# A change to a kernel

A Trainium2 kernel in raw Bass. Each change is traced through the code before it is run; then its result is given, and at the end why.

## The inputs

From the reference program:

~~~python
D_MODEL = 1024
BATCH = 1
SEQ = 256
DEPTH = 2
HEAD_DIM = 64
MIX_WIDTH = D_MODEL
A_HEADS = 4
DIFF_QK_DIM = HEAD_DIM // 2
DIFF_V_DIM = HEAD_DIM
B_HEADS = 6
C_HEADS = 6
DILATED_PATTERNS = ((128, 1), (512, 4), (2048, 16))
Q_BLOCK = 128
ROPE_THETA = 10000.0
D_FF = 2816
CONV_WIDTH = 3
NORM_EPS = 1e-6
SUBLN_EPS = 1e-5
FORGET_BIAS_INIT = 4.0
A_Q = A_HEADS * 2 * DIFF_QK_DIM
A_K = A_HEADS * 2 * DIFF_QK_DIM
A_V = A_HEADS * DIFF_V_DIM
B_W = B_HEADS * HEAD_DIM
C_W = C_HEADS * HEAD_DIM
IN_COLS = A_Q + A_K + A_V + 3 * B_W + 3 * C_W + C_HEADS
GRID_W = 64
EPS = 1e-6
NA_HEADS = 6
NA_WIN_H = 8
NA_WIN_W = 16
A_WIDTH = NA_HEADS * HEAD_DIM
MLA_HEADS = 6
MLA_Q_RANK = 256
MLA_KV_RANK = 128
MLA_NOPE = 64
MLA_ROPE = 32
MLA_QK = MLA_NOPE + MLA_ROPE
MLA_V = 64
B_WIDTH = MLA_HEADS * MLA_V
CONV_GROUPS = 4
CONV_CH = CONV_GROUPS * HEAD_DIM
CONV_W = 3
C_WIDTH = CONV_CH
D_MIX = A_WIDTH + B_WIDTH + C_WIDTH
IN_COLS_2 = sum(IN_SIZES)
N_EXPERTS = 16
EXPERT_FF = 1024
def setup_inputs(seed=0):
    out = dict(first_inputs(seed))
    for name, value in second_inputs(seed + 1).items():
        if name != "x":
            out[name + "_2"] = value
    return out
def setup_inputs(seed=0):
    import zlib
    import numpy as np
    out = dict(_drawn_inputs(seed))
    spreads = {}
    factors = {'g_attn': 3.952,
     'diff_lambda': 3.565,
     'subln_g': 5.825,
     'g_mlp': 3.276,
     'conv_b': 4.23,
     'q_norm_a_2': 3.117,
     'k_norm_a_2': 3.32,
     'cq_norm_2': 3.652,
     'q_norm_b_2': 3.806,
     'k_norm_b_2': 3.653,
     'b_router_2': 8.0}
    for name, (base, spread) in spreads.items():
        noise = np.random.default_rng([zlib.crc32(name.encode()), seed]).standard_normal(out[name].shape)
        drawn = base * np.exp(spread * noise) if base else spread * noise
        out[name] = jnp.asarray(drawn.astype(out[name].dtype))
    for name, factor in factors.items():
        out[name] = (out[name] * factor).astype(out[name].dtype)
    return out
~~~

## The kernel

This version passes the check below. Parts that the changes do not touch are left out, as marked.

~~~python
import math
import numpy as np
import concourse.bass as bass
from concourse import mybir
from contextlib import ExitStack
F32 = mybir.dt.float32
ALU = mybir.AluOpType
ACT = mybir.ActivationFunctionType
AX = mybir.AxisListType
P = 128
T = 256
NC_ = T // P
D = 1024
KD = D // P
DEPTH = 2
N = 512
# ... lines 17 to 19 left out
DFF = 2816
FCH = DFF // P
UPT = FCH // 2
# ... lines 23 to 28 left out
NEG = -1.0e30
B1_Q = {"A": 0, "B": 768, "C": 1920}
B1_K = {"A": 256, "B": 1152, "C": 2304}
B1_V = {"A": 512, "B": 1536, "C": 2688}
QA2, KA2, VA2, HC2, BC2, CC2, CQ2, CKV2, KR2 = 0, 384, 768, 1152, 1408, 1664, 1920, 2176, 2304
CAUSAL_KEYS = ((0, P), (P, T))
ALL_KEYS = ((0, T), (T, T))
SLOTS = 6
TILE = 4096
IN1_ORDER = (0, 1, 2, 3, 4, 5)
LAST_IN = 5
# ... lines 40 to 46 stand in the diff
MOD_BANK = 2
DOWN_BANK = {1: 5, 6: 7, 5: 6, 2: 4, 3: 0, 7: 3, 4: 1}
DOWN_FIRST = (1, 6, 5, 7, 2, 3, 4)
DOWN_NEXT = (1, 2, 6, 5, 7, 3, 4)
DOWN_LAST = (1, 6, 5, 3, 2, 7, 4)
DOWN_SUMS = (0, 1, 2, 3, 5, 4)
DOWN_TAIL = (3, 5, 4)
IN_STEPS = ((1, 0), (2, 0), (1, 1), (2, 1), (6, 0), (7, 0), (5, 0), (3, 0), (4, 0), (6, 1), (7, 1), (5, 1), (3, 1), (4, 1),
            (1, 2), (2, 2), (6, 2), (7, 2), (5, 2), (3, 2), (4, 2))
IN_SUMS = (("t2", 0), ("s1", 0), ("s2", 0), ("t1", 0), ("s3", 0), ("s4", 0), ("t4", 0), ("t3", 1), ("t2", 1), ("t1", 1), ("t4", 1),
           ("t3", 2), ("t2", 2), ("t1", 2), ("t4", 2))
IN_READS = ((2, 0), (6, 0), (7, 0), (2, 1), (5, 0), (3, 0), (4, 0), (6, 1), (7, 1), (5, 1), (3, 1), (4, 1),
            (2, 2), (6, 2), (7, 2), (5, 2), (3, 2), (4, 2))
IN_NEEDS = {1: (), 2: (), 6: ("s2", "t2"), 7: ("s3", "t3"), 5: ("s1", "t1"), 3: ("s4",), 4: ("t4",)}
UP_STEPS = (1, 2, 6, 7, 5, 3, 4)
UP_BANK = {1: 5, 2: 7, 6: 6, 7: 4, 5: 3, 3: 0, 4: 1}
# ... lines 63 to 74 stand in the diff
def _b1_tiles():
    tiles = MODS_FIRST[:]
    for l in range(DEPTH):
        for i, j in enumerate(IN1_ORDER):
            tiles.append((l, "in", j))
            if l == 0 and i in MOD_AT:
                tiles += [(0, "mod", q) for q in MOD_AT[i]]
        tiles += [(MODS[l][q][0], "mod", MODS[l][q][1]) for q in FOLD_AFTER[l].get(("in", LAST_IN), ())]
        tiles.append((l, "out", 0))
        for t in [(l, "out", 1)] + [(l, "up", j) for j in range(UPT)] + [(l, "down", j) for j in range(NDOWN)]:
            tiles.append(t)
            tiles += [(MODS[l][q][0], "mod", MODS[l][q][1]) for q in FOLD_AFTER[l].get(t[1:], ())]
    return tiles
NDOWN = (FCH + 3) // 4
# ... lines 89 to 116 left out
UP_SEVEN = [UPT - UP_WHOLE[l] for l in range(DEPTH)]
def _tab():
    at = 0
# ... lines 120 to 142 left out
NFG = DEPTH * KD * CH + 32 - CH
PAIRS1 = [("A", i) for i in range(AH)] + [("B", i) for i in range(BH // 2)] + [("C", i) for i in range(CH // 2)]
NP1 = len(PAIRS1)
FIRST_C = PAIRS1.index(("C", 0))
OUT_BANK = {(0, 0): 4, (0, 1): 2, (1, 0): 1, (1, 1): 3}
SCALED = 2 * (NP1 - AH) - 1
QK_BLOCK = {"A": (0, 2), "B": (4, 7), "C": (10, 13)}
MAPS2 = NAH + MLH
MIXED = ((0, 384), (HC2, 256), (CQ2, 384))
NEAR = ((0, 0, 0), (1, 1, 128), (2, 2, 256), (6, 3, HC2), (7, 7, HC2 + 128))
# ... lines 153 to 159 stand in the diff
    "b1_cumsum_ready": 2, "b1_weighted": AH + 1, "b1_probsT_by_dve": NP1 - AH, "b1_dots_or_rden": 1 + SCALED, "b1_lambda_exps": 1,
    "b1_diff_sumsq": AH, "b1_diff_rstd": 1, "b1_diff_ready": 1,
    "b1_heads_flipped": 1, "b1_heads_by_dve": 1, "b1_heads_by_act": 1,
    "b1_conv_done": UPT, "b1_up_by_act": (len(UP_ACTS[0]), len(UP_ACTS[1])), "b1_product_ready": UPT,
}
B2_COUNT = {
    "b2_bias_loaded": 16 * 16, "b2_latent_done": 8, "b2_latent_by_act": 4, "b2_latent_by_dve": 4,
    "b2_block_flipped": 5, "b2_block_ready": 5, "b2_x_flipped": 8, "b2_x_by_act": 4, "b2_x_by_dve": 4,
    "b2_out_flipped": 5, "b2_out_by_act": 3, "b2_out_by_dve": 2, "b2_out_done": 6,
    "b2_mix_sumsq": 4, "b2_mix_mean": 2, "b2_mix_rstd": 2,
# ... lines 170 to 181 left out
}
G_COUNT = {
    "g_dve_step": 4, "g_act_step": 3, "g_chosen": 2, "g_weighted": 1, "g_rows_done": 4, "g_rows_by_dve": 3,
    "g_rows_by_act": 1, "g_weights_flipped": 1, "g_weights_ready": 1, "g_gate_silu": 2,
    "g_hidden_flipped": 2, "g_result_by_act": 1, "g_result_by_dve": 1,
    "g_scatter_done": 4, "g_scatter_added": 4,
}
NORMS1 = 2 * DEPTH
STREAM_COUNT = {
    "b1_sumsq": 4 * NORMS1, "b1_normed": 2 * NORMS1, "b1_stream_flipped": 4 * NORMS1, "b1_stream_by_act": 8 * NORMS1,
# ... lines 192 to 198 stand in the diff
}
COUNTS = {**B1_COUNT, **STREAM_COUNT, **B2_COUNT, **G_COUNT, **SHARED_COUNT}
HEAD_LOADED = ("head_or_row_loaded", "head_or_left_loaded", "head_loaded")
ONCE = ("cols_loaded", "x_loaded", "first_tab_loaded", *HEAD_LOADED, "rows_loaded", "gate_bias", "csil", "rpb_loaded",
        "rpb_copied", "router_loaded", "pads_cleared", "fin_gain", "fin_sumsq", "fin_mean", "fin_rstd", "fin_scaled", "out_stored")
MISCOUNT = []
class Count:
    def __init__(self, sems, turn, counts, step, block=0):
        self.sems, self.turn, self.counts, self.step, self.block = sems, turn, counts, step, block
        self.sent, self.last = {}, None
    def at(self, name, k):
        if self.turn is None:
            return self.sems[name], k
        per = self.counts[name]
        if name in SHARED_COUNT:
            return self.sems[name], sum(per[:self.turn + self.block]) + k
        return self.sems[name], (sum(per[:self.turn]) if isinstance(per, tuple) else self.turn * per) + k
    def up(self, name=None):
# ... lines 217 to 220 left out
    def own(self):
        return self.at(*self.last)
# ... lines 223 to 228 left out
def two_blocks(nc, a, out):
    ctx = ExitStack()
    with ctx:
# ... lines 232 to 244 left out
        wide = sb("wide", [P, 6160])
        extra = sb("extra", [P, 10240])
# ... lines 247 to 251 left out
        pT = spare[:, 1536:2560].rearrange("p (a n) -> p a n", a=2)
        sc = sb("sc", [P, 768])
        ps = [ctx.enter_context(nc.psum_tensor(f"ps{i}", [P, N], F32)) for i in range(8)]
        small = {}
        at = [0]
# ... lines 257 to 312 left out
        causal, mult = tb("causal"), tb("mult")
        h8 = hT[:, :].rearrange("p (k t) -> p k t", k=KD)
        xn = wide[:, 0:2048].rearrange("p (c d) -> p c d", c=2)
        proj1 = wide[:, 0:2 * IN1].rearrange("p (c n) -> p c n", c=2)
        proj2 = wide[:, 0:2 * IN2].rearrange("p (c n) -> p c n", c=2)
        prod = wide[:, 0:FCH * T].rearrange("p (f t) -> p f t", f=FCH)
# ... lines 319 to 332 left out
        vb = wide[:, 4672:5440].rearrange("p (c h d) -> p c h d", c=2, h=MLH)
        cv2 = wide[:, 5440:5952].rearrange("p (c n) -> p c n", c=2)
        xk = wide[:, 0:2048].rearrange("p (c k q) -> p c k q", c=2, k=KD)
        spill = pT[:, :, :].rearrange("p a n -> p (a n)")
        rl = sm[:, 1, 0:256].rearrange("p (c t) -> p c t", c=2)
        squares = sm[:, :, :].rearrange("p a n -> p (a n)")
        xsT = wide[:, 2048:3072].rearrange("p (k s) -> p k s", k=KD)
        hid = wide[:, 3072:4096]
        hidT = wide[:, 2048:3072].rearrange("p (e k s) -> p e k s", e=EG, k=KD)
        ysb = wide[:, 3072:4096]
        once = (extra[:, 8192:10240], wide[:, 4096:6144], hT[:, 0:2048], spare[:, 768:2816])
# ... lines 344 to 347 left out
        rsel = pT[:, 0, 0:256]
        rcum = pT[:, 0, 256:512]
# ... lines 350 to 367 left out
            seen[b1_slot(t)] += 32 if tile[1] == "up" else 16
# ... lines 369 to 437 left out
        def down_pairs(j):
            return 2 if 4 * j + 4 <= FCH else 1
        def down_weights(l, j):
            v = slot_at(B1_AT[(l, "down", j)]).rearrange("p (g e n m) -> p e n g m", g=2, e=2, n=2)
# ... lines 442 to 445 left out
        def down_scratch(j):
            if j == NDOWN - 1:
                t1, t2, t4 = qk[:, 6656:7168], spare[:, 1536:2048], spare[:, 2048:2560]
                s1, s2, s4 = spare[:, 2560:2688], spare[:, 2688:2816], wide[:, 5632:5760]
# ... lines 450 to 452 left out
            else:
                t1, t2, t4 = (qk[:, 2048 + 1024 * i:3072 + 1024 * i] for i in range(3))
                s1, s2, s4 = (qk[:, 5888 + 256 * i:6144 + 256 * i] for i in range(3))
                if j == 0:
                    s1, s2, s4 = wide[:, 5632:5888], wide[:, 5888:6144], spare[:, 2560:2816]
# ... lines 458 to 467 left out
        in_s1, in_s2, in_s4 = (qk[:, 2560 + N * i:2560 + N * (i + 1)].rearrange("p (g t) -> p g t", g=4) for i in range(3))
        def in_bank(m, r):
            return (2, 0, 3, 1)[IN_STEPS.index((m, r)) % 4]
        def in_done(s, m, r):
            if m == 4:
                return tile_done, b1_used(B1_AT[(1, "in", 2 * r + 1)])
            return s.at("b1_block_done", sum(q != 4 for q, _ in IN_STEPS[:IN_STEPS.index((m, r)) + 1]))
# ... lines 475 to 485 left out
        def up_block(s, L, m, j):
            if m == 4:
                return tile_done, b1_used(B1_AT[(L, "up", j)])
            return s.at("b1_block_done", (6, 18)[L] + 6 * (j - UP_WHOLE[L]) + UP_STEPS.index(m) + 1)
        def up_read(s, L, m, j):
            if m == 1:
                return up_act(s, L, "copy", j)
            return s.at("b1_proj_by_dve", (6, 18)[L] + 6 * (j - UP_WHOLE[L]) + UP_READS.index(m) + 1)
        def up_rows_summed(s, L, name):
            return s.at("b1_summed", (0, 15)[L] + {"s2": 1, "t3": 2, "t2": 3, "t1": 4, "t4": 5}[name])
        def up_summed(s, L, name, j):
            if name in ("s1", "s3"):
                return s.at("b1_scaled_or_summed", SCALED + 4 * (j - UP_WHOLE[L]) + {"s1": 2, "s3": 4}[name])
            if name == "s2" and j == UP_WHOLE[L]:
# ... lines 500 to 505 stand in the diff
                return 6 - 2 * (q % 2)
            return 4 + q % 2 if q < MOD_AT[LAST_IN][0] else 7 - q % 2
# ... lines 508 to 513 stand in the diff
        def down_block(s, L, m):
            if m == 4:
                return tile_done, b1_used(B1_AT[(L, "down", NDOWN - 1)])
            return s.at("b1_block_done", (6, 18)[L] + 6 * UP_SEVEN[L] + DOWN_LAST.index(m) + 1)
        def r2(l, name):
            o, n = R2[name]
            o += 2 * NR1 + l * NR2
            return rows[:, o:o + n]
        def half1(p, e):
            kind, i = PAIRS1[p]
            qb_, kb_ = QK_BLOCK[kind]
# ... lines 525 to 534 left out
        def map2(m):
            if m < NAH:
                return dict(kind="N", q=qT[:, m // 2, :], k=kN[:, m, :], scale=HD ** -0.5, h=m)
# ... lines 538 to 545 left out
        def _(sp):
            bias = a["b_mod"].rearrange("l (s d) -> l s d", s=6)
            sp.dma_start(cols[:, :], a["cols"]).then_inc(sems["cols_loaded"], 16)
            def mod_tile(t):
                L, _, j = B1_TILES[t]
                src = a["w_mod"][L, :, j * N:(j + 1) * N].rearrange("(k p) n -> p k n", p=P)
                sp.dma_start(slot_at(t).rearrange("p (k n) -> p k n", k=KD), src).then_inc(arrived[b1_slot(t)], 16)
            def half_in(i, ks, sem):
                t = FAST + i
                src = a["w_in"][0, :, IN1_ORDER[i] * N:(IN1_ORDER[i] + 1) * N].rearrange("(k p) n -> p k n", p=P)
# ... lines 556 to 575 left out
                         bias[0:1, 2::3, :].to_broadcast([P, 2, D])).then_inc(sems["gate_bias"], 16)
            for t, (L, kind, j) in enumerate(B1_TILES):
                if t < FAST + HALVED:
                    continue
                if (L, kind, j) == (0, "down", 1):
# ... lines 581 to 588 left out
                                 bias[1:2, 2, :].to_broadcast([P, D])).then_inc(sems["gate_bias"], 16)
# ... lines 590 to 593 left out
                                 bias[1:2, 5, :].to_broadcast([P, D])).then_inc(sems["gate_bias"], 16)
# ... lines 595 to 599 left out
                elif kind == "in":
                    w = min(N, IN1 - j * N)
                    src = a["w_in"][L, :, j * N:j * N + w].rearrange("(k p) n -> p k n", p=P)
                    sp.dma_start(d8[:, :, 0:w], src).then_inc(sem, 16)
                elif kind == "out":
                    src = a["w_out"][L, :, j * N:(j + 1) * N].rearrange("(k p) n -> p k n", p=P)
# ... lines 606 to 611 left out
                else:
                    nf = min(4, FCH - 4 * j)
# ... lines 614 to 617 left out
            for L in range(DEPTH):
                s = Count(sems, L, COUNTS, None, DEPTH)
                def head_tile(t):
# ... lines 621 to 634 left out
                    elif kind == "out":
                        src = a["w_out_2"][L, :, j * N:(j + 1) * N].rearrange("(k p) n -> p k n", p=P)
# ... lines 637 to 706 left out
                sp.dma_start(last[:, 1, :, 0:N], rows_[:, 1, :, 0:N]).then_inc(sems["head_or_left_loaded"], 16)
                sp.dma_start(last[:, 1, :, N:EFF], rows_[:, 1, :, N:EFF]).then_inc(arrived[pair_slot(LAST_UNIT)], 16)
            for n in range(2):
                for c in range(2):
                    v = slice(n * N, (n + 1) * N)
# ... lines 712 to 715 left out
        def _(pe):
# ... lines 717 to 736 left out
            def weigh(s, pre, m, blocks, v):
# ... lines 738 to 740 left out
                for i, (c, kc) in enumerate(blocks):
                    first = kc == 0
                    final = i + 1 == len(blocks) or blocks[i + 1][0] != c
                    last = mm(ps[2 + m % 2][:, c * HD:(c + 1) * HD], pT[:, m % 2, i * P:(i + 1) * P], v(kc),
# ... lines 745 to 764 left out
            for L in range(DEPTH):
                s = Count(sems, L, COUNTS, "dve_step")
                def modulation(q):
                    l, i = MODS[L][q]
                    b = mod_bank(L, q)
                    pe.wait_ge(*s.at("b1_mod_summed", q + 1 - (FAST if L == 0 else 0)))
                    if b == MOD_BANK:
                        pe.wait_ge(*s.at("b1_product_ready", UP_WHOLE[L]))
                        pe.wait_ge(*s.at("b1_mod_ready", q))
                    elif q >= 2:
                        pe.wait_ge(*s.at("b1_mod_ready", q - 1))
                    if i // 2 in (2, 5):
                        last = mm(ps[b][:, :], ones, mod_sum(L, q), start=True, stop=True)
                    else:
                        for n in range(4):
                            last = mm(ps[b][:, n:n + 1], mod_sum(L, q)[:, n * P:(n + 1) * P], ones[:, 0:1],
                                      start=True, stop=True)
                            if L == 0 and q == MOD_AT[LAST_IN][1] and n == 2:
                                last.then_inc(tile_done, 2)
                    if L == 0 and q in MOD_AT[LAST_IN]:
                        last.then_inc(s.up("b1_mod_col"), 1)
                    else:
                        last.then_inc(tile_done, 1)
                def modulation_raw(q):
                    t = q
                    pe.wait_ge(*b1_loaded(t))
                    if q >= 2:
                        pe.wait_ge(*s.at("b1_raw_copied", 2))
# ... lines 793 to 798 left out
                def modulation_col(q):
# ... lines 800 to 803 left out
                    last.then_inc(s.up("b1_mod_col"), 1)
                def bank1(i, c):
                    return (4, 6)[c] if i == 2 else 2 * (i % 2) + c
                def linear1(i, j, c, ks=range(KD)):
                    w = min(N, IN1 - j * N)
# ... lines 809 to 822 left out
                    if c == 0:
                        last.then_inc(s.up("b1_block_done"), 1)
                    else:
                        last.then_inc(tile_done, 1)
                def unread(n):
                    for _ in range(n):
                        mm(ps[COL_BANK[1]][:, :], ident, tab[:, 0:N], start=True, stop=True)
# ... lines 830 to 899 left out
                def flip1(p):
                    if p < AH:
                        if p >= 2:
                            pe.wait_ge(*copied1(s, p - 2, 0))
                        if p >= 1:
                            n = N if p == 1 else T
# ... lines 906 to 948 left out
                def product1(m, r):
# ... lines 950 to 953 left out
                    for name in IN_NEEDS[m]:
                        key = (name, 0 if name[0] == "s" else r)
                        if key in IN_SUMS:
                            pe.wait_ge(*s.at("b1_summed", IN_SUMS.index(key) + 1))
# ... lines 958 to 971 left out
                    else:
                        last.then_inc(s.up("b1_block_done"), 1)
                if L == 0:
                    for i, j in enumerate(IN1_ORDER):
                        ks = high if i < HALVED else range(KD)
                        if i - 1 in MOD_AT:
                            linear1(i, j, 0, low)
                            for q in MOD_AT[i - 1]:
                                modulation(q)
# ... lines 981 to 986 left out
                        if i == LAST_IN:
                            pe.wait_ge(*s.at("b1_mod_ready", 8))
# ... lines 989 to 992 left out
                            modulation(8)
# ... lines 994 to 997 left out
                        if i == LAST_IN:
# ... lines 999 to 1002 left out
                            modulation(9)
                            pe.wait_ge(*s.at("b1_mod_ready", 9))
                        if i == 3:
                            pe.wait_ge(*s.at("b1_rotated", 2))
                        for u in FLIPS_AT.get(i, ()):
                            if u == 6:
                                pe.wait_ge(*s.at("b1_mod_ready", 10))
# ... lines 1010 to 1057 left out
                def folds(step):
                    for q in FOLD_AFTER[L].get(step, ()):
                        modulation(q)
                def out1(c, n, ks=(2, 3, 4, 5, 0, 1, 6, 7)):
                    t = B1_AT[(L, "out", n)]
                    if c == 0 and ks[0] == 2:
                        pe.wait_ge(*b1_loaded(t))
                    wt = slot_at(t).rearrange("p (k n) -> p k n", k=KD)
                    for k in ks:
                        last = mm(ps[OUT_BANK[c, n]][:, :], h8[:, k, c * P:(c + 1) * P], wt[:, k, :],
                                  start=k == 2, stop=k == 7)
                    if ks[-1] != 7:
                        return
                    if (c, n) == (1, 1):
                        last.then_inc(tile_done, 2)
                    else:
                        last.then_inc(s.up("b1_out_done"), 1)
                for p in range(NP1):
# ... lines 1076 to 1079 left out
                    if p == NP1 - 2:
                        pe.wait_ge(*s.at("att_max_ready", 2 * NP1 - 2))
                        pe.wait_ge(*s.at("att_out_read", FIRST_C))
                        out1(0, 0, (2, 3))
                    if p == NP1 - 1:
                        pe.wait_ge(*s.at("att_out_read", FIRST_C + 1))
                        out1(0, 0, (4, 5))
# ... lines 1087 to 1089 left out
                pe.wait_ge(*s.at("att_max_ready", 2 * NP1))
                pe.wait_ge(*s.at("b1_diff_ready", 1))
                for k in range(2):
                    for c in range(2):
                        last = nc.tensor.transpose(ps[k][:, c * P:(c + 1) * P], proj1[:, c, k * P:(k + 1) * P], ident)
                last.then_inc(s.up("b1_heads_flipped"), 1)
                pe.wait_ge(*s.at("att_out_read", NP1 - 1))
                out1(0, 0, (6,))
                weigh1(NP1 - 1)
                pe.wait_ge(*s.at("b1_heads_by_dve", 1))
                pe.wait_ge(*s.at("b1_heads_by_act", 1))
# ... lines 1101 to 1109 stand in the diff
                def up(j, o, n):
                    wt = slot_at(B1_AT[(L, "up", j)]).rearrange("p (k n) -> p k n", k=KD)
                    for half in (1, 0):
                        for f in range(2):
                            for k in range(KD):
                                w = half * 256 + f * P
                                last = mm(ps[2 * (j % 2) + half][:, f * T + o:f * T + o + n], wt[:, k, w:w + P],
                                          h8[:, k, o:o + n], start=k == 0, stop=k == KD - 1)
                    if o + n == T:
                        last.then_inc(tile_done, 1)
                pe.wait_ge(*b1_loaded(B1_AT[(L, "up", 0)]))
                stream_ready(2 * L + 1, 0)
# ... lines 1122 to 1129 stand in the diff
                up(1, 0, P)
                stream_ready(2 * L + 1, 1)
                up(0, P, P)
                folds(("up", 0))
                up(1, P, P)
                folds(("up", 1))
                def up_seven(j):
                    first = UP_WHOLE[L]
                    pe.wait_ge(*b1_loaded(B1_AT[(L, "up", j)]))
                    w, h = up_weights(L, j), in_rows()
                    s1, s2 = up_scratch(j)
                    blocks = {1: (w[0][0], h[0][0]), 2: (w[0][1], h[0][1]), 3: (w[0][1], h[1][1]), 4: (w[1][1], up_t4),
                              5: (s1, up_t1), 6: (s2, up_t2), 7: (w[1][0], h[1][0])}
                    for m in UP_STEPS:
                        if j > first:
                            pe.wait_ge(*up_read(s, L, m, j - 1))
                        elif m == 6 and L == 0:
                            pe.wait_ge(*s.at("b1_mod_ready", FOLD_AFTER[0][("up", first - 1)][-1] + 1))
# ... lines 1148 to 1164 left out
                        else:
                            last.then_inc(s.up("b1_block_done"), 1)
                for j in range(2, UPT):
# ... lines 1168 to 1173 left out
                    folds(("up", j))
                pe.wait_ge(*s.at("b1_product_ready", UPT - 1))
                def down(m, tiles, begin, end):
# ... lines 1177 to 1188 left out
                for j in range(DOWN_TAIL[0]):
                    pe.wait_ge(*b1_loaded(B1_AT[(L, "down", j)]))
                    for m in (DOWN_NEXT if j else DOWN_FIRST):
# ... lines 1192 to 1195 left out
                        last = down(m, (j,), j == 0, False)
                    last.then_inc(tile_done, 1)
                    folds(("down", j))
                for j in DOWN_TAIL:
                    pe.wait_ge(*b1_loaded(B1_AT[(L, "down", j)]))
                for m in DOWN_LAST:
                    if m == 4:
                        down(4, DOWN_TAIL[:1], False, False)
                        flip_stream(2, 0) if L == 0 else flip_raw(0, 0)
                        down(4, DOWN_TAIL[1:], False, True).then_inc(tile_done, len(DOWN_TAIL))
                    else:
                        down(m, DOWN_TAIL, False, True).then_inc(s.up("b1_block_done"), 1)
                s.end()
            stream.end()
            for L in range(DEPTH):
# ... lines 1211 to 1388 left out
                def warm(bank, n, cols_=N):
# ... lines 1390 to 1453 left out
                def outer(g, units):
                    for r in units:
# ... lines 1456 to 1461 left out
                        for k in ks:
                            for n in range(2):
                                for e in es:
                                    last = mm(ps[6 + n][e * CAP:(e + 1) * CAP, :], hidT[:, e, k, :],
                                              expert_row(n0, e, k)[:, n * N:(n + 1) * N],
                                              start=k == 0, stop=k == KD - 1)
                        last.then_inc(tile_done, PAIR)
                def scatter(s, c, n):
                    mm(ps[4 - 2 * c + n][:, :], pgT[:, c, :], ysb[:, n * N:(n + 1) * N], start=True, stop=True)\
# ... lines 1471 to 1517 left out
                def last_tail(sent):
# ... lines 1519 to 1521 left out
                    def last_row(k, n):
                        for e in es:
                            i = mm(ps[6 + n][e * CAP:(e + 1) * CAP, :], hidT[:, e, k, :],
                                   expert_row(LAST_UNIT, e, k)[:, n * N:(n + 1) * N], start=False, stop=k == KD - 1)
# ... lines 1526 to 1546 left out
        def _(act):
# ... lines 1548 to 1560 left out
            def pt_copy(s, pre, m, n):
# ... lines 1562 to 1564 left out
                av(pT[:, m % 2, 0:n], ps[6 + m % 2][:, 0:n], ACT.Copy).then_inc(s.up("att_probsT_ready"), 1)
            stream = Count(sems, None, COUNTS, "b1_normed")
            def square(n, c, h):
                v = slice(h * N, (h + 1) * N)
# ... lines 1569 to 1576 left out
            for L in range(DEPTH):
                s = Count(sems, L, COUNTS, "act_step")
                def raw_copy(q):
                    act.wait_ge(tile_done, b1_used(q))
                    if q >= 2:
                        act.wait_ge(*s.at("b1_mod_col", q - 1))
                    av(acc[:, 0, :], ps[RAW_BANK[q]][:, :], ACT.Copy).then_inc(s.up("b1_mod_raw_act"), 1)
                if L == 0:
# ... lines 1585 to 1589 left out
                    av(h8[:, 4:8, 0:P], ps[5][:, :].rearrange("p (k t) -> p k t", k=4), ACT.Copy)\
                        .then_inc(s.up("b1_raw_copied"), 1)
                    raw_copy(0)
                    act.wait_ge(*s.at("b1_gain_ready", 1))
                    evac_stream(0, 0, 0)
                    raw_copy(2)
                    act.wait_ge(*s.at("b1_gain_ready", 2))
                    act.wait_ge(*s.at("b1_raw_copied", 2))
# ... lines 1598 to 1632 left out
                def product_copies(r):
                    act.wait_ge(*in_done(s, 1, r))
                    for n in range(2):
                        o = (2 * r + n) * N
                        av(proj1[:, 0, o:o + N], ps[in_bank(1, r)][:, :], ACT.Copy).then_inc(s.up("b1_proj_by_act"), 1)
                if L == 0:
                    for i, j in enumerate(IN1_ORDER):
                        act.wait_ge(*s.at("b1_block_done", i + 1))
                        w = min(N, IN1 - j * N)
                        av(proj1[:, 0, j * N:j * N + w], ps[4 if i == 2 else 2 * (i % 2)][:, 0:w], ACT.Copy)\
# ... lines 1643 to 1648 left out
                        if i == LAST_IN:
# ... lines 1650 to 1690 left out
                act.wait_ge(*s.at("b1_gain_ready", 3 if L == 0 else 0))
# ... lines 1692 to 1694 left out
                def tap(j):
# ... lines 1696 to 1701 left out
                    for f in range(2):
                        av(y[:, f, :], gp[:, f, :], ACT.Identity, scale=cc1(L, "conv_w", 2 * FCH + 2 * j + f),
                           bias=cc1(L, "conv_b", 2 * j + f)).then_inc(s.up("b1_up_by_act" if f else None), 1)
                def silu(j):
# ... lines 1706 to 1708 left out
                    av(pT[:, j % 2, :], sm[:, j % 2, :], ACT.Silu).then_inc(s.up("b1_up_by_act"), 1)
# ... lines 1710 to 1725 left out
                    act.wait_ge(sems["gate_bias"], 48)
                    act.dma_start(gfin, a["g_final"].to_broadcast([P, D])).then_inc(sems["gate_bias"], 16)
                if L == 0:
                    act.wait_ge(*s.at("b1_gain_ready", 5))
# ... lines 1730 to 1736 left out
            mix = [Count(sems, l, COUNTS, "act_step", DEPTH) for l in range(DEPTH)]
            def mean_square(c, h, to, dump=pT):
                return av(dump[:, h, :], x[:, c, h * N:(h + 1) * N], ACT.Square, scale=1.0 / 32.0,
                          accum_out=to[:, 2 * c + h:2 * c + h + 1])
            def fin_squares(c, h):
# ... lines 1742 to 1744 left out
                mean_square(c, h, ssn, wide[:, 0:D].rearrange("p (a n) -> p a n", a=2)).then_inc(sems["fin_sumsq"], 1)
# ... lines 1746 to 1759 left out
            for L in range(DEPTH):
# ... lines 1761 to 1872 left out
                for c in range(2):
                    mixed_squares(2, c, pT[:, 0, :])
# ... lines 1875 to 1911 left out
                def group(g):
# ... lines 1913 to 1922 left out
                    for n in range(2):
                        av(hid[:, n * N:(n + 1) * N], ps[n][:, :], ACT.Silu).then_inc(s.up("g_gate_silu"), 1)
                    act.wait_ge(tile_done, g_used(L, g, G_TILES - (2 if isinstance(g, int) else 1)))
                    av(ysb[:, 0:N], ps[6][:, :], ACT.Copy).then_inc(s.up("g_result_by_act"), 1)
# ... lines 1927 to 1931 left out
        def _(pool):
# ... lines 1933 to 1951 left out
            for L in range(DEPTH):
                s = Count(sems, L, COUNTS, "pool_step")
# ... lines 1954 to 1993 left out
            for L in range(DEPTH):
                s = Count(sems, L, COUNTS, "pool_step", DEPTH)
# ... lines 1996 to 2038 left out
        def _(dve):
# ... lines 2040 to 2065 left out
            mix = [Count(sems, l, COUNTS, "dve_step", DEPTH) for l in range(DEPTH)]
# ... lines 2067 to 2096 left out
            for L in range(DEPTH):
                s = Count(sems, L, COUNTS, "dve_step")
                def accumulate(q, ks=range(KD)):
                    l, i = MODS[L][q]
                    t = B1_AT[(l, "mod", i)]
                    dve.wait_ge(*b1_loaded(t))
                    same = q - (3 if L == 0 and q >= EARLY[0] else 2)
                    if same >= (EARLY[0] if L == 0 and q >= EARLY[0] else 0):
                        was, of = MODS[L][same]
                        dve.wait_ge(tile_done, b1_used(B1_AT[(was, "mod", of)]))
                    wt = slot_at(t).rearrange("p (k n) -> p k n", k=KD)
                    total = mod_sum(L, q)
                    if ks[0] == 0:
                        ts(total, wt[:, 0, :], csil[:, 0:1], None, ALU.mult).then_inc(s.up(), 1)
                    for k in ks[ks[0] == 0:]:
                        dve.wait_ge(*s.own())
                        stt(total, wt[:, k, :], csil[:, k:k + 1], total, ALU.mult, ALU.add)\
                            .then_inc(s.up("b1_mod_summed" if k == KD - 1 else None), 1)
                def mod_out(q):
                    l, i = MODS[L][q]
                    t = B1_AT[(l, "mod", i)]
                    b = mod_bank(L, q)
                    if L == 0 and q < FAST:
                        b = COL_BANK[q]
                        dve.wait_ge(*s.at("b1_mod_col", q + 1))
                    elif L == 0 and q in MOD_AT[LAST_IN]:
                        dve.wait_ge(*s.at("b1_mod_col", FAST + 1 + MOD_AT[LAST_IN].index(q)))
                    else:
                        dve.wait_ge(tile_done, b1_used(t))
                    if i // 2 in (2, 5):
                        n = i - 4 if i < 6 else i - 8
                        dve.wait_ge(sems["gate_bias"], 16 if l == 0 else 32 if i < 6 else 48)
                        tt(gates[:, n, :], ps[b][:, :], gates[:, n, :], ALU.add).then_inc(s.up("b1_mod_ready"), 1)
                    else:
                        tt(modc[:, 4 * i:4 * i + 4], ps[b][:, 0:4], cc1(l, "b_mod", 4 * i, 4), ALU.add)\
                            .then_inc(s.up("b1_mod_ready"), 1)
                def ab(l, which, g):
                    dve.wait_ge(*s.own())
                    o = 8 + 24 * which
                    stt(acol[:, 8 * which:8 * which + 8], modc[:, o:o + 8], 1.0, cc1(l, g, 0, 8), ALU.add, ALU.mult)\
                        .then_inc(s.up("b1_gain_ready"), 1)
                    dve.wait_ge(*s.own())
                def raw_copy(q):
                    dve.wait_ge(tile_done, b1_used(q))
                    if q >= 2:
                        dve.wait_ge(*s.at("b1_mod_col", q - 1))
                    cp(acc[:, 1, :], ps[RAW_BANK[q]][:, :]).then_inc(s.up("b1_mod_raw_dve"), 1)
                def half_gain(o):
                    dve.wait_ge(*s.own())
                    stt(acol[:, o:o + 4], modc[:, 8 + o:12 + o], 1.0, cc1(0, "g_attn", o, 4), ALU.add, ALU.mult)\
                        .then_inc(s.up("b1_gain_ready"), 1)
                    dve.wait_ge(*s.own())
                if L == 0:
                    dve.wait_ge(*stream.at("b1_stream_flipped", 4))
                    cp(h8[:, 4:8, P:T], ps[7][:, :].rearrange("p (k t) -> p k t", k=4)).then_inc(s.up("b1_raw_copied"), 1)
                    mod_out(0)
                    raw_copy(1)
                    mod_out(1)
# ... lines 2155 to 2159 left out
                    mod_out(2)
                    mod_out(3)
                    half_gain(4)
                    dve.wait_ge(*s.at("b1_raw_copied", 2))
# ... lines 2164 to 2244 left out
                def out1(p):
                    kind, i = PAIRS1[p]
                    src = ps[2 + p % 2]
                    dve.wait_ge(*s.at("att_values_done", p + 1))
                    if kind == "A":
                        tt(oA[:, i, 0, :, :], src[:, 0:2 * HD].rearrange("p (c d) -> p c d", c=2),
                           rden[:, 4 * p:4 * p + 2].unsqueeze(2).to_broadcast([P, 2, HD]), ALU.mult)\
                            .then_inc(s.up("att_out_read"), 1)
                    else:
                        cp(h8[:, head_block(p), :], src[:, 0:T]).then_inc(s.up("att_out_read"), 1)
# ... lines 2255 to 2271 left out
                def rows_sum(name):
# ... lines 2273 to 2283 left out
                    tt(out_, p, q, op).then_inc(s.up("b1_summed"), 1)
                def weights_sum(name, r):
                    w = in_weights(r)
                    if name == "t1":
                        dve.wait_ge(*in_done(s, 1, r))
                        tt(w[0][0], w[1][1], in_t2, ALU.subtract).then_inc(s.up("b1_summed"), 1)
                    elif name == "t2":
# ... lines 2291 to 2293 left out
                        else:
                            dve.wait_ge(*s.at("b1_summed", 0))
                        tt(in_t2, w[0][1], w[0][0], ALU.add).then_inc(s.up("b1_summed"), 1)
                    elif name == "t3":
                        for n in range(2):
                            dve.wait_ge(*b1_loaded(B1_AT[(1, "in", 2 * r + n)]))
                        tt(w[0][1], w[1][1], w[0][1], ALU.subtract).then_inc(s.up("b1_summed"), 1)
                    else:
                        dve.wait_ge(*in_done(s, 2, r))
                        tt(w[1][0], in_t2, w[1][0], ALU.subtract).then_inc(s.up("b1_summed"), 1)
                def joined(m, r):
                    a_, b_ = slice(2 * r * N, (2 * r + 1) * N), slice((2 * r + 1) * N, (2 * r + 2) * N)
# ... lines 2306 to 2320 left out
                if L == 0:
                    for i, j in enumerate(IN1_ORDER):
                        for q in SUM_AT.get(i, ()):
                            accumulate(q)
                        if i == LAST_IN:
                            mask1(0)
                            mod_out(8)
                            mod_out(9)
                        dve.wait_ge(tile_done, b1_used(B1_AT[(L, "in", j)]))
                        w = min(N, IN1 - j * N)
                        cp(proj1[:, 1, j * N:j * N + w], ps[6 if i == 2 else 2 * (i % 2) + 1][:, 0:w]).then_inc(s.up("b1_proj_by_dve"), 1)
                        if i == LAST_IN:
                            mask1(1)
                        else:
                            for q in MOD_AT.get(i, ()):
                                mod_out(q)
# ... lines 2337 to 2348 left out
                else:
# ... lines 2350 to 2371 left out
                    rotate("A", 16, 16)
                    joined(6, 1)
                    weights_sum("t3", 2)
                    joined(7, 1)
                    weights_sum("t2", 2)
                    joined(5, 1)
                    forget_log()
                    joined(3, 1)
                    joined(4, 1)
                    rotate("B", 12, 32)
                    joined(2, 2)
# ... lines 2383 to 2390 stand in the diff
                    mask1(1)
                if L == 0:
                    ab(0, 1, "g_mlp")
                for p in range(NP1):
                    if p < AH:
                        difference(p)
                        if p == 0:
                            forget_rows()
                        mask1(p + 2, (0,))
                    if p == NP1 - 1:
                        diff_norm()
                    if AH <= p + 1 < NP1:
                        inverse(p + 1, 0)
                    if p >= 1:
                        out1(p - 1)
# ... lines 2406 to 2415 left out
                out1(NP1 - 1)
                def residual(bank, c, n, gate, name, i):
                    tmp = sm[:, i % 3, :]
                    tt(tmp, ps[bank][:, :], gates[:, 2 * gate + n, :], ALU.mult).then_inc(s.up(), 1)
                    dve.wait_ge(*s.own())
                    xv = x[:, c, n * N:(n + 1) * N]
                    tt(xv, xv, tmp, ALU.add).then_inc(s.up(name), 1)
                def out_residual(c, n):
                    if (c, n) == (1, 1):
                        dve.wait_ge(tile_done, b1_used(B1_AT[(L, "out", 1)]))
                    else:
# ... lines 2427 to 2435 stand in the diff
                    accumulate(11, range(0, 3))
                out_residual(1, 0)
                evac_stream(which, 0, 24)
                if L == 0:
                    mod_out(10)
                    accumulate(11, range(3, KD))
                out_residual(1, 1)
                norm_stream(which, 1)
                if L == 0:
                    accumulate(12, range(0, 4))
                evac_stream(which, 1, 24)
                if L == 0:
                    accumulate(12, range(4, KD))
                    mod_out(11)
                    accumulate(13)
                    accumulate(14)
                def conv(j):
# ... lines 2453 to 2457 left out
                    for tap_, sh in ((1, 1), (0, 2)):
                        if tap_ == 0:
                            dve.wait_ge(*s.own())
                        for f in range(2):
                            stt(y[:, f, sh:T], gp[:, f, 0:T - sh], cc1(L, "conv_w", tap_ * FCH + 2 * j + f),
                                y[:, f, sh:T], ALU.mult, ALU.add)\
                                .then_inc(s.up("b1_conv_done" if (tap_, f) == (0, 1) else None), 1)
                def product(j):
                    dve.wait_ge(*up_act(s, L, "silu", j))
                    v = up_joined(j)[:, 0, :, :] if j >= UP_WHOLE[L] else ps[2 * (j % 2)][:, :].rearrange("p (f t) -> p f t", f=2)
                    tt(prod[:, 2 * j:2 * j + 2, :], pT[:, j % 2, :].rearrange("p (f t) -> p f t", f=2), v, ALU.mult)\
                        .then_inc(s.up("b1_product_ready"), 1)
                def up_rows_sums():
                    h = in_rows()
                    dve.wait_ge(tile_done, b1_used(B1_AT[(L, "up", UP_WHOLE[L] - 1)]))
                    dve.wait_ge(*stream.at("b1_stream_by_act", 16 * L + 16))
                    tt(h[1][0], h[1][1], h[1][0], ALU.subtract).then_inc(s.up("b1_summed"), 1)
                    dve.wait_ge(*s.own())
                    tt(up_t2, h[1][0], h[0][0], ALU.add).then_inc(s.up("b1_summed"), 1)
                    dve.wait_ge(*s.own())
                    tt(up_t1, h[1][1], up_t2, ALU.subtract).then_inc(s.up("b1_summed"), 1)
                    tt(up_t4, up_t2, h[0][1], ALU.subtract).then_inc(s.up("b1_summed"), 1)
                def up_second(j):
                    w, (s1, s2) = up_weights(L, j), up_scratch(j)
                    dve.wait_ge(*up_summed(s, L, "s1", j))
                    tt(s2, s1, w[0][0], ALU.subtract).then_inc(s.up("b1_summed"), 1)
                def up_fourth(j):
                    w, (s1, s2) = up_weights(L, j), up_scratch(j)
                    dve.wait_ge(*s.own())
                    tt(w[0][1], w[0][1], s2, ALU.subtract).then_inc(s.up("b1_summed"), 1)
# ... lines 2488 to 2507 left out
                def down_sums(j):
                    w, r = down_weights(L, j), down_rows(j)
                    (t1, t2, t4), (s1, s2, s4) = down_scratch(j)
                    dve.wait_ge(*b1_loaded(B1_AT[(L, "down", j)]))
                    if 2 <= j < NDOWN - 1:
                        dve.wait_ge(tile_done, b1_used(B1_AT[(L, "down", j - 2)]))
# ... lines 2514 to 2523 left out
                    tt(t4, t2, w[1][0], ALU.subtract).then_inc(s.up("b1_summed"), 1)
                def up_gated(j):
                    product(j)
                    for q in READ_AFTER[L].get(j, ()):
                        mod_out(q)
                first = UP_WHOLE[L]
                for j in range(first - 1):
                    conv(j)
                    up_gated(j)
                    if L == 0:
                        for q in SUM_WHOLE[j]:
                            accumulate(q)
                up_second(first)
                up_rows_sums()
                if L == 0:
# ... lines 2539 to 2546 stand in the diff
                    up_gated(j - 1)
                    if j in SUM_PARTS[L]:
                        accumulate(*SUM_PARTS[L][j])
                    if j == UPT - 1:
                        down_sums(0)
                    up_join(j, UP_READS[1:])
                conv(UPT - 1)
                up_gated(UPT - 1)
# ... lines 2555 to 2566 stand in the diff
                def gated(src, n):
                    dve.wait_ge(*s.own())
                    tt(tmp, src, gates[:, 2 + n, :], ALU.mult).then_inc(s.up(), 1)
                    dve.wait_ge(*s.own())
                def add(c, n, name=None, op=ALU.add):
                    xv = x[:, c, n * N:(n + 1) * N]
                    tt(xv, xv, tmp, op).then_inc(s.up(name), 1)
                def down_done(m):
                    dve.wait_ge(*down_block(s, L, m))
                    return ps[DOWN_BANK[m]][:, :]
                if L == DEPTH - 1:
                    tt(gmix, c2(0, "norm_mix", 0, 8), cols[:, NLIVE - 8:NLIVE], ALU.mult).then_inc(sems["fin_gain"], 1)
                if L == 0:
# ... lines 2580 to 2582 left out
                    tt(w[0][1], w[1][1], w[0][1], ALU.subtract).then_inc(s.up("b1_summed"), 1)
# ... lines 2584 to 2618 left out
            dve.wait_ge(sems["gate_bias"], 64)
# ... lines 2620 to 2626 left out
            for L in range(DEPTH):
# ... lines 2628 to 2759 left out
                def near_add(c, n):
                    dve.wait_ge(*s.at("b2_out_done", 2 * c + n + 1))
                    xv = x[:, c, n * N:(n + 1) * N]
                    tt(xv, ps[4 - 4 * c + n][:, :], xv, ALU.add).then_inc(s.up(), 1)
                def far_add(c, n):
# ... lines 2765 to 2768 left out
                    xv = x[:, c, n * N:(n + 1) * N]
# ... lines 2770 to 2838 left out
                def group(g):
# ... lines 2840 to 2861 left out
                    for n in range(2):
                        hv = hid[:, n * N:(n + 1) * N]
# ... lines 2864 to 2867 left out
                    def add(i, c, n):
                        dve.wait_ge(*s.at("g_scatter_done", i + 1))
                        xv = x[:, c, n * N:(n + 1) * N]
# ... lines 2871 to 2874 left out
                    cp(ysb[:, N:2 * N], ps[7][:, :]).then_inc(s.up("g_result_by_dve"), 1)
# ... lines 2876 to 2970 left out
~~~

## The check

Each version is built for the chip and then run in the instruction-level simulator with its race detector on. The run must end, and the outputs must be finite and agree with the reference within bounds. A version can fail by a data race, a semaphore race, a deadlock, NaN or inf, wrong values, a read of memory that it has not written, or a refusal by the build. The simulator fills memory that was never written with NaN and refuses most reads of bytes that still belong to an earlier tile.

## Change 1, to the kernel above

~~~diff
--- before.py
+++ after.py
@@ -40,7 +40,8 @@
 MOD_AT = {3: (4, 5), 4: (6, 7), 5: (8, 9)}
 SUM_AT = {2: (4,), 3: (5,), 4: (6, 7), 5: (8, 9)}
 FLIPS_AT = {3: (0, 1, 2, 3), 4: (4,), 5: (5, 6)}
-MODS = ([(0, i) for i in (0, 2, 1, 3, *range(4, 12))] + [(1, i) for i in range(10)], [(1, 10), (1, 11)])
+MODS = ([(0, i) for i in (0, 2, 1, 3, *range(4, 12))] + [(1, i) for i in (*range(4), *range(6, 10))],
+        [(1, i) for i in (4, 5, 10, 11)])
 FAST = 4
 HALVED = 3
 EARLY = (10, 0)
@@ -63,12 +64,11 @@
 UP_READS = (2, 6, 7, 5, 3, 4)
 UP_WHOLE = (5, 2)
 FOLD_AFTER = ({("in", LAST_IN): (10,), ("out", 1): (11,), ("up", 0): (12,), ("up", 1): (13,), ("up", 2): (14, 15), ("up", 3): (16,),
-               ("up", 4): (17, 18), ("up", 7): (19,), ("up", 9): (20,), ("down", 2): (21,)}, {("up", 6): (0,), ("up", 7): (1,)})
-READ_AFTER = ({0: (12,), 1: (13,), 2: (14, 15), 3: (16,), 8: (19,), 10: (20,)}, {6: (0,), 7: (1,)})
+               ("up", 4): (17, 18), ("up", 8): (19,)}, {("in", LAST_IN): (0, 1), ("up", 6): (2,), ("up", 7): (3,)})
+READ_AFTER = ({0: (12,), 1: (13,), 2: (14, 15), 3: (16,), 9: (19,)}, {6: (2,), 7: (3,)})
 SUM_WHOLE = {0: (15,), 1: (16,), 2: (17,), 3: (18,)}
-SUM_FIRST = ({5: (19, range(0, 2)), 6: (19, range(4, 6)), 7: (20, range(0, 2)), 8: (20, range(4, 6))}, {})
-SUM_PARTS = ({5: (19, range(2, 4)), 6: (19, range(6, 8)), 7: (20, range(2, 4)), 8: (20, range(6, 8))},
-             {3: (0, range(0, 3)), 4: (0, range(3, 6)), 5: (0, range(6, 8)), 6: (1, range(0, 4)), 7: (1, range(4, 8))})
+SUM_PARTS = ({6: (19, range(0, 2)), 7: (19, range(2, 5)), 8: (19, range(5, 8))},
+             {3: (2, range(0, 3)), 4: (2, range(3, 6)), 5: (2, range(6, 8)), 6: (3, range(0, 4)), 7: (3, range(4, 8))})
 RAW_BANK = (0, 1, 5, 7)
 COL_BANK = (2, 3, 5, 7)
 MODS_FIRST = [(0, "mod", i) for _, i in MODS[0][:FAST]]
@@ -153,7 +153,7 @@
 FAR = ((3, 4, CQ2), (4, 5, CQ2 + 128), (5, 6, CQ2 + 256))
 B1_COUNT = {
     "b1_out_done": 3, "b1_mix_added": 4, "b1_mlp_added": 4, "b1_mod_raw_act": (2, 0), "b1_mod_raw_dve": (2, 0),
-    "b1_mod_col": (6, 0), "b1_mod_summed": (18, 2), "b1_mod_ready": (22, 2), "b1_gain_ready": (5, 0), "b1_raw_copied": (1, 0), "b1_block_done": (12 + 6 * UP_SEVEN[0], 24 + 6 * UP_SEVEN[1]), "b1_summed": (11 + 2 * UP_SEVEN[0], 25 + 2 * UP_SEVEN[1]),
+    "b1_mod_col": (6, 0), "b1_mod_summed": (16, 4), "b1_mod_ready": (20, 4), "b1_gain_ready": (5, 0), "b1_raw_copied": (1, 0), "b1_block_done": (12 + 6 * UP_SEVEN[0], 24 + 6 * UP_SEVEN[1]), "b1_summed": (11 + 2 * UP_SEVEN[0], 25 + 2 * UP_SEVEN[1]),
     "b1_scaled_or_summed": (SCALED + 4 * UP_SEVEN[0], SCALED + 4 * UP_SEVEN[1]), "b1_gate_done": 1, "b1_gate_read": 1, "b1_gate_folded": 1,
     "b1_proj_by_act": 6, "b1_proj_by_dve": (6 + 6 * UP_SEVEN[0], 18 + 6 * UP_SEVEN[1]), "b1_rotated": 2, "b1_qk_flipped": 8,
     "b1_qk_ready": 8, "b1_forget_abs": 1, "b1_forget_log": 1, "b1_forget_ready": 1, "b1_cumsum_done": 1,
@@ -192,7 +192,7 @@
     "b1_stream_by_dve": 8 * NORMS1, "b1_square_mean": 2 * NORMS1, "b1_rstd": 2 * NORMS1,
 }
 SHARED_COUNT = {
-    "dve_step": (285, 179, 86, 86), "act_step": (42, 45, 32, 32), "pool_step": (13, 13, 11, 9),
+    "dve_step": (271, 193, 86, 86), "act_step": (42, 45, 32, 32), "pool_step": (13, 13, 11, 9),
     **{"att_" + name: (n, n, MAPS2, MAPS2) for name, n in (
         ("scores_done", NP1), ("max_ready", 2 * NP1), ("probs_ready", 2 * NP1),
         ("probs_flipped", 2 * NP1 - AH), ("probsT_ready", NP1), ("values_done", NP1), ("out_read", NP1))},
@@ -500,6 +500,8 @@
                 return up_rows_summed(s, L, "s2")
             return s.at("b1_summed", (0, 15)[L] + 2 * (j - UP_WHOLE[L]) + {"s2": 5, "s4": 6}[name])
         def mod_bank(L, q):
+            if L and q < 2:
+                return 6 + q
             if L or q > FOLD_AFTER[0][("up", UP_WHOLE[0] - 1)][-1]:
                 return MOD_BANK
             if q >= EARLY[0]:
@@ -508,6 +510,8 @@
         def mod_sum(L, q):
             if L == 0 and q >= EARLY[0]:
                 return (acc[:, 1, :], wide[:, FCH * T:FCH * T + N], acc[:, 0, :])[q % 3]
+            if L and q < 2:
+                return (pT[:, 0, :], wide[:, FCH * T:FCH * T + N])[q]
             return acc[:, q % 2, :]
         def down_summed(s, L, j):
             return s.at("b1_summed", (5, 20)[L] - 1 + 2 * UP_SEVEN[L] + DOWN_SUMS.index(j) + 1)
@@ -1101,9 +1105,15 @@
                 out1(0, 0, (0, 1))
                 pe.wait_ge(*s.at("att_out_read", NP1))
                 out1(0, 0, (7,))
-                out1(0, 1)
+                if L:
+                    modulation(0)
+                out1(0, 1, (2, 3, 4, 5))
+                if L:
+                    modulation(1)
+                out1(0, 1, (0, 1, 6, 7))
                 out1(1, 0, (2, 3, 4, 5))
-                folds(("in", LAST_IN))
+                if L == 0:
+                    modulation(10)
                 out1(1, 0, (0, 1, 6, 7))
                 flip_stream(2 * L + 1, 0)
                 out1(1, 1)
@@ -1122,8 +1132,7 @@
                 pe.wait_ge(*s.at("b1_mix_added", 3))
                 folds(("out", 1))
                 up(0, 0, P)
-                if L == 0:
-                    pe.wait_ge(*s.at("b1_mod_ready", 11))
+                pe.wait_ge(*s.at("b1_mod_ready", 2 if L else 11))
                 flip_stream(2 * L + 1, 1)
                 pe.wait_ge(*b1_loaded(B1_AT[(L, "up", 1)]))
                 pe.wait_ge(*s.at("b1_mix_added", 4))
@@ -2383,8 +2392,11 @@
                     weights_sum("t1", 2)
                     joined(6, 2)
                     weights_sum("t4", 2)
+                    dve.wait_ge(*s.own())
+                    accumulate(0, range(0, 4))
                     joined(7, 2)
                     joined(5, 2)
+                    accumulate(0, range(4, KD))
                     mask1(0)
                     joined(3, 2)
                     joined(4, 2)
@@ -2427,9 +2439,12 @@
                         dve.wait_ge(*s.at("b1_out_done", 2 * c + n + 1))
                     residual(OUT_BANK[c, n], c, n, 0, "b1_mix_added", 2 * c + n)
                 which = 2 * L + 1
-                if L == 0:
-                    accumulate(10)
+                accumulate(1 if L else 10)
+                if L:
+                    mod_out(0)
                 out_residual(0, 0)
+                if L:
+                    mod_out(1)
                 out_residual(0, 1)
                 norm_stream(which, 0)
                 if L == 0:
@@ -2539,8 +2554,6 @@
                     mod_out(17)
                     mod_out(18)
                 for j in range(first, UPT):
-                    if j in SUM_FIRST[L]:
-                        accumulate(*SUM_FIRST[L][j])
                     conv(j - 1)
                     up_join(j, UP_READS[:1])
                     up_fourth(j)
@@ -2555,12 +2568,9 @@
                 down_sums(1)
                 down_sums(2)
                 down_sums(3)
-                if L == 0:
-                    accumulate(21)
                 down_sums(5)
                 down_sums(4)
                 if L == 0:
-                    mod_out(21)
                     ab(1, 0, "g_attn")
                     ab(1, 1, "g_mlp")
                 both, more, tmp = sm[:, 0, :], sm[:, 1, :], sm[:, 2, :]
~~~

### Trace

1. The hunks in diff order.
 - `MODS`: layer-1 tiles 4 and 5 move from list 0 to list 1.
 - `FOLD_AFTER`, `READ_AFTER`, `SUM_PARTS`, `SUM_FIRST`: q=19 moves to after up 8, and q=20 and 21 of L=0 vanish. L=1 has q=0..3.
 - `B1_COUNT`: `b1_mod_summed` becomes (16, 4) and `b1_mod_ready` (20, 4).
 - `SHARED_COUNT`: `dve_step` becomes 271 and 193.
 - `mod_bank`: L=1 q=0,1 use banks 6 and 7.
 - `mod_sum`: L=1 q=0 uses `pT[:, 0, :]`, and q=1 uses `wide[:, 5632:6144]`.
 - PE out phase: `modulation(0)` and `modulation(1)` are added for L=1, with `out1(0, 1)` split.
 - PE `flip_stream(.., 1)`: it now waits for `b1_mod_ready` 2 in L=1.
 - DVE input stage of L=1: `accumulate(0)` in two parts.
 - DVE out phase: `accumulate(1)`, `mod_out(0)`, `mod_out(1)`.
 - Removed: the `SUM_FIRST` calls, `accumulate(21)` and `mod_out(21)`.

2. Counts. L=0 sums q=4..19, which is 16, and reads q=0..19, which is 20. L=1 sums and reads 4. One full `accumulate` has one `ts` and seven `stt`; the last `stt` counts on `b1_mod_summed`, so seven land on `dve_step`. Two moved sums give 285-14=271 and 179+14=193. Both constants match.

3. Do the L=0 indices still name the right tiles? q=12..15 are (1,0..3), q=16,17 are (1,6),(1,7), and q=18,19 are (1,8),(1,9). `ab(1, 0)` reads `modc[8:16]`, from i=2,3. `ab(1, 1)` reads `modc[32:40]`, from i=8,9, both read before it. q=16 now writes `modc[24:28]` after product 3, where the MLP shift of layer 0 lived. PE issues `up(0, P, P)` after `stream_ready(2 * L + 1, 1)`, and the silu that product 3 waits for needs later up blocks, so the shift's readers are finished by then. Ordered, as far as the printed lines carry it.

4. Can q=19 stall? Its tile follows up 8. The six-slot predecessor of that tile in the sequence 17, 18, up5, up6, up7, up8, 19 is q=17, folded after up 4. `accumulate(19, range(0, 2))` at j=6 can therefore get its data. The last part is at j=8, PE folds it after up 8, and `READ_AFTER` takes it after product 9. `modulation(19)` uses bank 2 and waits for `b1_mod_ready` 19, which q=0..18 supply. `UP_BANK` and `DOWN_BANK` do not contain bank 2.

5. Tile order in L=1. The tiles after the last input tile are (1,4), (1,5), out 0, out 1. `tile_done` goes up at `modulation(0)`, then at `modulation(1)`, then by 2 at `out1(1, 1)`. That is list order. The predecessors of the two mod tiles are input tiles 0 and 1, released in step r=0, so the `accumulate(0)` load is not blocked. The total number of B1 tiles is unchanged and the shift is 4 slots.

6. Is there a circular wait in the out phase? PE `modulation(0)` needs sum 1, made before attention. DVE runs `accumulate(1)`, then `mod_out(0)`. PE `modulation(1)` needs sum 2, which does not depend on it. `out1(0, 1, (2, 3, 4, 5))` starts bank 2 at k=2 and returns without an increment; the second part ends with k=7 and increments `b1_out_done`. Bank 7 in between leaves the bank 2 group alone. No cycle.

7. Banks 6 and 7. Their last earlier readers are the copies of the transposed probabilities in the attention. PE passes `att_out_read` NP1 before either modulation, so the last weighting and its copies are done. `flip_stream(.., 1)` then waits for `b1_mod_ready` 2, protecting both gate reads if it takes these banks. Its own bank lines are left out. `OUT_BANK` uses 4, 2, 1, 3.

8. The sum of q=1. `wide[:, 5632:6144]` overlaps `proj1` c=1, columns 2560 to 3071, the C keys and values. `accumulate(1)` comes after DVE `out1(NP1 - 1)`, which waits for `att_values_done` NP1. Those values have been consumed. `prod` ends at 22*256=5632, so it begins just below. This buffer holds.

9. The sum of q=0. Does `pT[:, 0, :]` survive from `accumulate(0)` to its reader? DVE writes it around `joined(7, 2)`, before the attention loop. Its only reader is PE `modulation(0)`, after `att_out_read` NP1, so it must live through all NP1 = 4+3+3 = 10 pairs.

10. Who else writes those bytes meanwhile? ACT has `av(pT[:, m % 2, 0:n], ps[6 + m % 2][:, 0:n], ACT.Copy).then_inc(s.up("att_probsT_ready"), 1)`. PE `weigh` reads `pT[:, m % 2, i * P:(i + 1) * P]` and writes `ps[2 + m % 2][:, c * HD:(c + 1) * HD]`. Does block 1 use that pair? The calls are left out. DVE `out1(p)` for kind A reads `src = ps[2 + p % 2]` with `src[:, 0:2 * HD]` split `(c d)`, precisely the layout `weigh` produces. `att_probsT_ready` also has NP1 per block-1 layer, and both helpers are defined before the block-1 loop and take a `pre` argument. So pair 0 and pair 2 of the differential heads copy into `pT[:, 0, 0:384]`, with three causal blocks of 128.

11. Trace for L=1. After input: `pT[:, 0, :]` holds the per-partition sums of `w_mod` tile 4. Pair 0: ACT overwrites columns 0..383 with transposed probabilities. Pair 2 does it again. At the end PE multiplies `ones` by this buffer into bank 6. `mod_out(0)` adds the bias and puts the result in `gates[:, 0, :]`, and `out_residual(0, 0)` and `(1, 0)` scale the mix by it. The first 384 columns of the layer-1 attention gate would be column sums of probabilities.

12. Would a race be reported before that? The overwrite has a path behind it: the copy waits on PE flips, which need probabilities made from scores that DVE handles after `accumulate(0)` in its program. PE's later read follows `probsT_ready`. The overwrite looks ordered, so the damage is in value. Probabilities are finite, so no NaN follows.

13. Other L=1 sums: q=2,3 use `acc[:, 0, :]` and `acc[:, 1, :]` with bank 2 after product 2, with `b1_mod_ready` 2 and 3, as their numbers require. `mod_out(0)` and `mod_out(1)` wait for `gate_bias` 32, and each precedes the first residual using its half. Nothing wrong there.

14. Weighing. Counts, tile order and banks close. The one break is the lifetime of `pT[:, 0, :]` across the layer-1 attention, which holds on every schedule if kind A runs through `pt_copy`, as the output layout indicates. The remaining doubt is the hidden call lines. The forecast is finite but wrong outputs.

Verdict before the run: it gives wrong values (chance of passing: 27 in 100).

### Result

The version failed with a data race.

~~~text
RaceCondition: Single-core race (core 0)
READ(extra) without proper synchronization with prior op WRITE(extra) which is DVE instruction #760, but this READ is only synchronized with DVE instructions through #758.
Prior Instruction I-8609 : DVE TensorTensor wait:S[gate_bias]>=32 out=[dt.float32@extra_set+7168:[[10240, 128], [1, 512]]] in=[dt.float32@ps6_set:[[512, 128], [1, 512]], dt.float32@extra_set+7168:[[10240, 128], [1, 512]]] op=AluOpType.add  update:S[b1_mod_ready]++1
Current Instruction I-8611 : DVE TensorTensor wait:S[b1_out_done]>=4 out=[dt.float32@spare_set:[[2816, 128], [1, 512]]] in=[dt.float32@ps4_set:[[512, 128], [1, 512]], dt.float32@extra_set+7168:[[10240, 128], [1, 512]]] op=AluOpType.mult  update:S[dve_step]++1
~~~

## Trying a fix

The message names two DVE instructions. I-8609 adds ps6 to `gates[:, 0, :]` at extra+7168 and raises `b1_mod_ready`: `mod_out(0)`. I-8611 multiplies ps4 by that half after `b1_out_done` 4: `out_residual(0, 0)`. That count comes from PE and does not prove #760 complete; DVE is synchronized with its own instructions only through #758. The change put gate read and residual back to back without `s.own()`; `mod_out(1)` before `out_residual(0, 1)` has the same slip. Steps 9 to 11 rightly found a separate fault: the early sum in `pT[:, 0, :]` is overwritten during attention. A repair must supply an own wait after each gate read and build the q=0 sum after DVE `out1(NP1 - 1)`, which waits for `att_values_done`. Moving the sum beats `acc`, whose uses in attention are left out.

~~~diff
--- before.py
+++ after.py
@@ -2393,9 +2393,6 @@
                     joined(6, 2)
                     weights_sum("t4", 2)
-                    dve.wait_ge(*s.own())
-                    accumulate(0, range(0, 4))
                     joined(7, 2)
                     joined(5, 2)
-                    accumulate(0, range(4, KD))
                     mask1(0)
                     joined(3, 2)
@@ -2440,10 +2437,15 @@
                     residual(OUT_BANK[c, n], c, n, 0, "b1_mix_added", 2 * c + n)
                 which = 2 * L + 1
+                if L:
+                    dve.wait_ge(*s.own())
+                    accumulate(0)
                 accumulate(1 if L else 10)
                 if L:
                     mod_out(0)
+                    dve.wait_ge(*s.own())
                 out_residual(0, 0)
                 if L:
                     mod_out(1)
+                    dve.wait_ge(*s.own())
                 out_residual(0, 1)
                 norm_stream(which, 0)
~~~

Each own wait names the last `b1_mod_ready` increment, so both gate halves are written before they are read. The q=0 sum now starts after the last weighting, and `mod_out(0)` proves PE's read of it complete before the residual releases later users. Waits add no increments, and the moved sum keeps its eight, so all counts hold. No cycle arises, since PE runs the last weighting before `modulation(0)`. Hidden users of banks 6 and 7 or of `wide` remain the risk. Chance of passing: 80 in 100.

The patched version passed the check.

The run confirms that no data race is left in the simulator; the patched version was not run on a chip. The two waits behind the gate reads cure the race. Moving `accumulate(0)` out of the input stage was not needed against that race and takes back the change's early sum of q=0; it is needed only if the layer-1 attention writes `pT[:, 0, :]`. "A repair must supply" that move, and steps 9 to 11 "rightly found a separate fault", rest on left-out `pt_copy` and `weigh` calls; no run tested the move alone. "Each own wait names the last `b1_mod_ready` increment" is false: the one before `accumulate(0)` names the `att_out_read` increment of `out1(NP1 - 1)`.

## Why change 1 failed

The deciding rule is the message's, and the Trainium skill agrees: VectorE's pipeline flush does not make a same-engine read-after-write safe. Before the change, q=16 and q=17 summed these gates in layer 0, and many waited DVE steps lay between their reads and the layer-1 residual.

Chip harm is unclear. The skill measured stale reads for a per-partition statistic and for a tile's tail; here the gate's columns are read again in the order written.

The trace in hindsight. Step 13 failed: "each precedes the first residual using its half. Nothing wrong there." It took DVE program order for completion and never asked which wait covers the add. Printed code showed the need: `ab` starts with `dve.wait_ge(*s.own())` before it reads `modc`, and `residual` waits between its two operations.

Steps 10 to 12 and 14 forecast that `pT[:, 0, :]` is overwritten during layer-1 attention. No run bears that out: the failing run reports only the gate race, and the patched version moved the sum, so its pass says nothing of the old place. Step 10 inferred the calls of `pt_copy` and `weigh` from an output layout and let that inference carry the verdict; the first cause in the tries took it over as found. Step 14 was false in calling this "The one break": the missing wait between each gate write and its residual is a break as well, and it is the one that the run reported.

Recounted, the numbers of step 2 (271, 193) and step 4 (q=17 as the six-slot predecessor) hold.

To carry over. When a change moves a VectorE write right in front of a VectorE read of the same bytes, find the wait that covers the writer's own increment; a wait on another engine's semaphore, here PE's `b1_out_done`, need not cover it.
